# A change to a kernel

A Trainium2 kernel in Tile. Each change is traced through the code before it is run; then its result is given, and at the end why.

## The inputs

From the reference program:

~~~python
D_MODEL = 2048
BATCH = 1
SEQ = 512
DEPTH = 1
N_META = 16
EXPAND = 2
D_MIX = EXPAND * D_MODEL
D_CONV_BR = D_MIX // 2
D_SSD = D_MIX - D_CONV_BR
SSD_HEAD_DIM = 64
SSD_HEADS = D_SSD // SSD_HEAD_DIM
SSD_GROUPS = 8
SSD_HEADS_PER_GROUP = SSD_HEADS // SSD_GROUPS
SSD_STATE = 128
SSD_CONV_WIDTH = 4
SSD_CHUNK = 128
D_XBC = D_SSD + 2 * SSD_GROUPS * SSD_STATE
CONF_WIDTH = 31
D_IN_PROJ = 3 * D_CONV_BR + D_SSD + D_XBC + SSD_HEADS
EPS = 1e-5
kernel_name = "hymba_conformer_ssd_hybrid"
_first_inputs = setup_inputs
_narrow_inputs = setup_inputs
~~~

The reference program's inputs, by name, type and shape:

~~~text
x: float32 [1, 512, 2048]
meta_tokens: float32 [16, 2048]
norm_w: float32 [1, 2048]
w_in: float32 [1, 2048, 12320]
conf_dw_w: float32 [1, 31, 2048]
conf_dw_b: float32 [1, 2048]
conf_ln_g: float32 [1, 2048]
conf_ln_b: float32 [1, 2048]
ssd_conv_w: float32 [1, 4, 4096]
ssd_conv_b: float32 [1, 4096]
dt_bias: float32 [1, 32]
A_log: float32 [1, 32]
D_skip: float32 [1, 32]
ssd_norm_w: float32 [1, 2048]
w_out: float32 [1, 4096, 2048]
final_norm_w: float32 [2048]
~~~

## The kernel

This version passes the check below. Parts that the changes do not touch are left out, as marked.

~~~python
from contextlib import ExitStack
import concourse.bass as bass
import concourse.tile as tile
from concourse import mybir
from concourse.masks import make_identity
from concourse._compat import with_exitstack
F32 = mybir.dt.float32
F32R = mybir.dt.float32r
I32 = mybir.dt.int32
BF16 = mybir.dt.bfloat16
AF = mybir.ActivationFunctionType
ALU = mybir.AluOpType
PSUM = bass.MemoryType.PSUM
DRAM = bass.MemoryType.DRAM
P = 128
D = 2048
KT = D // P
SEQ = 512
META = 16
L = SEQ + META
NA = META + 2 * P
NB = 2 * P
HALVES = ((0, NA), (NA, NB))
GROUPS = 8
HPG = 4
HEADS = GROUPS * HPG
PD = 64
CONVW = 31
EPS = 1e-5
C_VAL, C_GATE, C_SILU, C_Z, C_XS, C_B, C_C, C_DT = (
    0, 2048, 4096, 6144, 8192, 10240, 11264, 12288)
C_END = 12320
DT0 = C_END - P
DTP = C_DT - DT0
NCH = 5
EARLY = 100000
WARM = 84
LAG = 3
class Weights:
    def __init__(self, tc, pool, sources, ahead):
        self.tc, self.nc, self.pool = tc, tc.nc, pool
        self.sources, self.ahead = sources, ahead
        self.ready, self.emitted, self.taken = [], 0, 0
    def load(self, i):
        src = self.sources[i]
        n = src.shape[1]
        raw = self.pool.tile([P, 1024], F32, tag="wraw", bufs=3, name=f"wraw{i}")
        self.nc.sync.dma_start(raw.rearrange("p (k c) -> p k c", k=n), src)
        return raw, n
    def split(self, i, raw, n, engine, parts=1):
        nc = self.nc
        hi = self.pool.tile([P, 1024], F32R, tag="whi", bufs=3, name=f"whi{i}")
        lo = self.pool.tile([P, 1024], F32R, tag="wlo", bufs=3, name=f"wlo{i}")
        for q in range(parts):
            c = slice(q * 1024 // parts, (q + 1) * 1024 // parts)
            nc.scalar.copy(hi[:, c], raw[:, c])
            engine.tensor_sub(lo[:, c], raw[:, c], hi[:, c].bitcast(F32))
        self.ready.append((hi.rearrange("p (k c) -> p k c", k=n),
                           lo.rearrange("p (k c) -> p k c", k=n)))
        self.emitted = i + 1
    def prime(self, count):
        for i in range(self.emitted, min(count, len(self.sources))):
            with self.tc.high_priority(offset=EARLY):
                raw, n = self.load(i)
                self.split(i, raw, n, self.nc.vector)
    def next(self):
        self.prime(self.taken + 1 + self.ahead)
        self.taken += 1
        return self.ready.pop(0)
@with_exitstack
def kernel_body(
# ... lines 72 to 75 left out
    norm_w: bass.AP,
    w_in: bass.AP,
    conf_dw_w: bass.AP,
    conf_dw_b: bass.AP,
# ... lines 80 to 86 left out
    ssd_norm_w: bass.AP,
    w_out: bass.AP,
    final_norm_w: bass.AP,
    out: bass.AP,
):
    nc = tc.nc
    V, S, G, T = nc.vector, nc.scalar, nc.gpsimd, nc.tensor
    def early(offset=2000):
        return tc.high_priority(offset=offset)
    def chan_units(c0):
        return [w_in[0, h * 1024:(h + 1) * 1024, c0:c0 + P].rearrange("(k p) c -> p k c", p=P)
                for h in range(2)]
    def z_units(c0):
        return [w_in[0, q * 512:(q + 1) * 512, c0:c0 + 2 * P].rearrange("(k p) c -> p k c", p=P)
                for q in range(4)]
    KORDER = list(range(16, 32)) + list(range(16))
    def out_units(cb):
        return [w_out[0, KORDER[2 * i] * P:(KORDER[2 * i] + 2) * P,
                      cb * 512:(cb + 1) * 512].rearrange("(k p) c -> p k c", p=P)
                for i in range(16)]
    plan = [("dt", 0)]
    for g in range(GROUPS):
        plan += [("xs", 2 * g), ("xs", 2 * g + 1), ("B", g), ("C", g),
                 ("pair", 2 * g), ("z", g), ("pair", 2 * g + 1)]
    plan += [("cs", j) for j in range(KT)]
    sources = []
    for kind, j in plan:
        if kind == "dt":
            sources += chan_units(DT0)
        elif kind == "xs":
            sources += chan_units(C_XS + P * j)
        elif kind == "B":
            sources += chan_units(C_B + P * j)
        elif kind == "C":
            sources += chan_units(C_C + P * j)
        elif kind == "pair":
            sources += chan_units(C_GATE + P * j) + chan_units(C_VAL + P * j)
        elif kind == "z":
            sources += z_units(C_Z + 2 * P * j)
        else:
            sources += chan_units(C_SILU + P * j)
    for cb in range(4):
        sources += out_units(cb)
    ctx.enter_context(tc.manual_schedule(engines={mybir.EngineType.PE}))
    cp = ctx.enter_context(tc.tile_pool(name="cp", bufs=1, side="left"))
    hnp = ctx.enter_context(tc.tile_pool(name="hnp", bufs=1, side="left"))
    wp = ctx.enter_context(tc.tile_pool(name="wp", bufs=1, side="left"))
    cvp = ctx.enter_context(tc.tile_pool(name="cvp", bufs=1, side="left"))
    dr = ctx.enter_context(tc.tile_pool(name="dr", bufs=1, space=DRAM))
    mmp = ctx.enter_context(tc.tile_pool(name="mmp", bufs=4, space=PSUM))
    smp = ctx.enter_context(tc.tile_pool(name="smp", bufs=4, space=PSUM))
    def mm_bank(name):
        return mmp.tile([P, 512], F32, tag="mm", name=name)
    def sm_bank(name):
        return smp.tile([P, 512], F32, tag="sm", name=name)
    stream = Weights(tc, wp, sources, ahead=3)
    def rsqrt(dst, v, tmp_pool, n, tag):
        y = tmp_pool.tile([P, n], F32, tag=tag + "y", name=tag + "y")
        t = tmp_pool.tile([P, n], F32, tag=tag + "t", name=tag + "t")
        V.tensor_scalar(y.bitcast(I32), v.bitcast(I32), 1, None, op0=ALU.arith_shift_right)
        V.tensor_scalar(y.bitcast(I32), y.bitcast(I32), -1, 0x5F3759DF,
                        op0=ALU.mult, op1=ALU.add)
        for step in range(3):
            V.tensor_mul(t, y, y)
            V.scalar_tensor_tensor(t, t, -0.5, v, op0=ALU.mult, op1=ALU.mult)
            V.scalar_tensor_tensor(dst if step == 2 else y, t, 1.5, y,
                                   op0=ALU.add, op1=ALU.mult)
    ap_stack = ExitStack()
    ap = ap_stack.enter_context(tc.tile_pool(name="ap", bufs=1, side="right"))
    def sqrt_rsqrt(dst, v, root, tmp_pool, n, tag):
        y = tmp_pool.tile([P, n], F32, tag=tag + "y", name=tag + "y")
        t = tmp_pool.tile([P, n], F32, tag=tag + "t", name=tag + "t")
        V.reciprocal(y, root)
        V.tensor_mul(t, y, y)
        V.scalar_tensor_tensor(t, t, -0.5, v, op0=ALU.mult, op1=ALU.mult)
        V.scalar_tensor_tensor(dst, t, 1.5, y, op0=ALU.add, op1=ALU.mult)
    ident = cp.tile([P, P], F32, name="ident")
    make_identity(nc, ident)
    ones = cp.tile([P, P], F32, name="ones")
    G.memset(ones, 1.0)
    tri = ap.tile([P, P], F32, name="tri")
    G.affine_select(tri, ones, pattern=[[1, P]], compare_op=ALU.is_ge, fill=0.0,
                    base=0, channel_multiplier=-1)
    strict = ap.tile([P, P], F32, name="strict")
    G.affine_select(strict, ones, pattern=[[-1, P]], compare_op=ALU.is_ge, fill=0.0,
                    base=-1, channel_multiplier=1)
    m16 = ap.tile([P, 1], F32, name="m16")
    G.affine_select(m16, ones[:, 0:1], pattern=[[0, 1]], compare_op=ALU.is_ge, fill=0.0,
                    base=META - 1, channel_multiplier=-1)
    avg = cp.tile([P, P], F32, name="avg")
    G.memset(avg, 1.0 / D)
    eps = cp.tile([P, 1], F32, name="eps")
    G.memset(eps, EPS)
    cw = ap.tile([P, CONVW * KT], F32, name="cw")
    scw = ap.tile([P, P], F32, name="scw")
    prm = cp.tile([P, 96], F32, name="prm")
    DWB, LNG, LNB, SCB, SNW = 0, 16, 32, 48, 80
    hnh, hnl = [], []
    dtt = ap.tile([P, NCH, HEADS], F32, name="dtt")
    acum = ap.tile([P, NCH, HEADS], F32, name="acum")
    expa = ap.tile([P, NCH, HEADS], F32, name="expa")
    dts = ap.tile([P, NCH, HEADS], F32, name="dts")
    dec = ap.tile([P, NCH, HEADS], F32, name="dec")
    dskip = ap.tile([P, HEADS], F32, name="dskip")
    bias_b = ap.tile([P, HEADS], F32, name="bias_b")
    a_b = ap.tile([P, HEADS], F32, name="a_b")
    acum_d = dr.tile([P, P], F32, name="acum_d")
    yssd_d = dr.tile([KT, P, SEQ], F32, name="yssd_d")
    with tc.tile_pool(name="st", bufs=1, side="right") as st:
        xm = st.tile([META, D], F32, name="xm")
        xt = [st.tile([P, D], F32, name=f"xt{i}") for i in range(4)]
        nwr = st.tile([KT, P], F32, name="nwr")
        pr = st.tile([96, P], F32, name="pr")
        scwr = st.tile([P, P], F32, name="scwr")
        cwr = st.tile([124, 4, P], F32, name="cwr")
        nw = st.tile([P, KT], F32, name="nw")
        warm = st.tile([P, 1], F32, name="warm")
        junk = st.tile([P, D], BF16, name="junk")
        junk2 = st.tile([P, D], BF16, name="junk2")
        ss = st.tile([P, 8], F32, name="ss")
        var = st.tile([P, 5], F32, name="var")
        root = st.tile([P, 5], F32, name="root")
        rs = st.tile([P, 5], F32, name="rs")
        for k in range(KT):
            hnh.append(hnp.tile([P, L], F32R, tag="hn", bufs=2 * KT, name=f"hnh{k}"))
            hnl.append(hnp.tile([P, L], F32R, tag="hn", bufs=2 * KT, name=f"hnl{k}"))
        H, Q3 = D // 2, 3 * D // 4
        def square_act(i, t, rows):
            S.activation(junk[:rows, :t.shape[1]], t, AF.Square, accum_out=ss[:rows, i:i + 1])
        def square_dve(i, t, rows):
            V.tensor_tensor_reduce(out=junk2[:rows, :t.shape[1]], in0=t, in1=t, scale=1.0,
                                   scalar=0.0, op0=ALU.mult, op1=ALU.add,
                                   accum_out=ss[:rows, i:i + 1])
        def rstd_of(i, n):
            c = slice(i, i + n)
            S.activation(root[:, c], ss[:, c], AF.Sqrt, bias=eps, scale=1.0 / D)
            V.tensor_scalar(var[:, c], ss[:, c], 1.0 / D, EPS, op0=ALU.mult, op1=ALU.add)
            sqrt_rsqrt(rs[:, c], var[:, c], root[:, c], st, n, f"sr{i}")
        def scale(engine, t, c0, n, i, rows=P):
            engine.tensor_scalar(t[:, c0:c0 + n], t[:, c0:c0 + n], rs[:rows, i:i + 1], None,
                                 op0=ALU.mult)
        def fill(bank, k, c0, n):
            hi, lo = hnh[k], hnl[k]
            S.activation(hi[:, c0:c0 + n], bank[:, :n], AF.Copy, scale=nw[:, k:k + 1])
            V.scalar_tensor_tensor(lo[:, c0:c0 + n], bank[:, :n], nw[:, k:k + 1],
                                   hi[:, c0:c0 + n].bitcast(F32),
                                   op0=ALU.mult, op1=ALU.subtract)
        def tok_a(k):
            ks = slice(k * P, (k + 1) * P)
            b = sm_bank(f"hta{k}")
            T.transpose(b[:, META:META + P], xt[0][:, ks], ident)
            T.transpose(b[:, META + P:NA], xt[1][:, ks], ident)
            T.transpose(b[:, 0:META], xm[:, ks], ident[:META, :META])
            fill(b, k, 0, NA)
        def tok_b(k):
            ks = slice(k * P, (k + 1) * P)
            b = sm_bank(f"htb{k}")
            T.transpose(b[:, 0:P], xt[2][:, ks], ident)
            T.transpose(b[:, P:2 * P], xt[3][:, ks], ident)
            fill(b, k, NA, NB)
        def three(o, hi, lo, kk, c0, n, first, last):
            T.matmul(o, hi, hnh[kk][:, c0:c0 + n], start=first, stop=False)
            T.matmul(o, hi, hnl[kk][:, c0:c0 + n], start=False, stop=False)
            T.matmul(o, lo, hnh[kk][:, c0:c0 + n], start=False, stop=last)
        dt_banks = [mm_bank(f"dt_{h}") for h in range(2)]
        def dt_step(h, k):
            hi, lo = stream.ready[k // 8]
            c0, n = HALVES[h]
            three(dt_banks[h][:, :n], hi[:, k % 8], lo[:, k % 8], k, c0, n, k == 0, k == KT - 1)
        ENG = mybir.EngineType
        with tc.manual_schedule(engines={ENG.SP, ENG.Activation, ENG.DVE, ENG.Pool}):
            nc.sync.dma_start(xm, meta_tokens)
            nc.sync.dma_start(xt[0], x[0, 0:P])
            nc.sync.dma_start(xt[1][:, :H], x[0, P:2 * P, :H])
            nc.sync.dma_start(xt[1][:, H:], x[0, P:2 * P, H:])
            nc.sync.dma_start(nwr, norm_w[0].rearrange("(j p) -> j p", p=P))
            u0 = stream.load(0)
            u1 = stream.load(1)
            nc.sync.dma_start(xt[2], x[0, 2 * P:3 * P])
            nc.sync.dma_start(xt[3], x[0, 3 * P:4 * P])
            u2 = stream.load(2)
            for r0, src in ((0, conf_dw_b), (16, conf_ln_g), (32, conf_ln_b), (48, ssd_conv_b),
                            (80, ssd_norm_w)):
                n = src.shape[1] // P
                G.dma_start(pr[r0:r0 + n], src[0].rearrange("(j p) -> j p", p=P))
            G.dma_start(scwr, ssd_conv_w[0].rearrange("k (j p) -> (k j) p", p=P))
            V.memset(ss, 0.0)
            S.activation(warm, eps, AF.Sqrt)
            pw = mm_bank("pw")
            pn = sm_bank("pn")
            for i in range(WARM):
                T.transpose(pw[:, 0:P], ident, ident)
            T.transpose(pn[:, 0:KT], nwr, ident[:KT, :KT])
            square_dve(0, xm, META)
            square_act(1, xt[0], P)
            square_act(5, xt[1][:, :H], P)
            rstd_of(0, 2)
            square_act(6, xt[1][:, H:], P)
            scale(V, xm, 0, D, 0, META)
            scale(V, xt[0], 0, H, 1)
            V.tensor_add(ss[:, 2:3], ss[:, 5:6], ss[:, 6:7])
            rstd_of(2, 1)
            scale(V, xt[1], 0, 512, 2)
            S.copy(nw, pn[:, 0:KT])
            stream.split(0, *u0, G, parts=2)
            def late_params():
                G.dma_start(bias_b, dt_bias.to_broadcast([P, HEADS]))
                G.dma_start(a_b, A_log.to_broadcast([P, HEADS]))
                G.dma_start(dskip, D_skip.to_broadcast([P, HEADS]))
                G.dma_start(cwr, conf_dw_w[0].rearrange("k (j p) -> (k j) p", p=P)
                            .rearrange("(q r) p -> r q p", q=4))
            extra = {
                0: lambda: scale(V, xt[1], 512, 512, 2),
                1: lambda: scale(V, xt[0], H, 512, 1),
                2: lambda: stream.split(1, *u1, G),
                3: lambda: scale(V, xt[1], H, 512, 2),
                4: lambda: square_act(5, xt[2][:, :H], P),
                5: lambda: scale(V, xt[0], Q3, 512, 1),
                6: lambda: square_act(6, xt[2][:, H:], P),
                7: lambda: scale(V, xt[1], Q3, 512, 2),
                8: lambda: square_act(7, xt[3][:, :H], P),
                9: lambda: V.tensor_add(ss[:, 3:4], ss[:, 5:6], ss[:, 6:7]),
                10: lambda: (square_act(6, xt[3][:, H:], P), rstd_of(3, 1)),
                11: lambda: scale(V, xt[2], 0, H, 3),
                12: lambda: V.tensor_add(ss[:, 4:5], ss[:, 6:7], ss[:, 7:8]),
                13: lambda: rstd_of(4, 1),
                14: lambda: (scale(V, xt[3], 0, 512, 4), scale(G, xt[3], 512, 512, 4),
                             scale(G, xt[3], H, 512, 4), scale(G, xt[3], Q3, 512, 4)),
                15: lambda: scale(V, xt[2], H, 512, 3),
            }
            for k in range(KT):
                tok_a(k)
                extra[k]()
                if k == 2:
                    late_params()
                if k >= LAG:
                    dt_step(0, k - LAG)
            extra = {
                4: lambda: scale(V, xt[2], Q3, 512, 3),
                8: lambda: stream.split(2, *u2, G),
            }
            for k in range(KT):
                tok_b(k)
                extra.get(k, lambda: None)()
                if k < LAG:
                    dt_step(0, KT - LAG + k)
                else:
                    dt_step(1, k - LAG)
            for k in range(KT - LAG, KT):
                dt_step(1, k)
        stream.next()
        stream.next()
        pp = sm_bank("pp")
        T.transpose(pp[:, 0:96], pr, ident[:96, :96])
        V.tensor_copy(prm, pp[:, 0:96])
        pp2 = sm_bank("pp2")
        T.transpose(pp2[:, 0:P], scwr, ident)
        V.tensor_copy(scw, pp2[:, 0:P])
        pp3 = sm_bank("pp3")
        for q in range(4):
            T.transpose(pp3[:, q * 124:(q + 1) * 124], cwr[:, q], ident[:124, :124])
        V.tensor_scalar(cw, pp3[:, 0:496], 0.5, None, op0=ALU.mult)
        side_work = []
        def tick():
            if side_work:
                try:
                    next(side_work[0])
                except StopIteration:
                    side_work.pop(0)
        def drain():
            while side_work:
                tick()
        def chan_tile(name, halves):
            banks = [mm_bank(f"{name}_{h}") for h in range(len(halves))]
            for u in range(2):
                hi, lo = stream.next()
                for h, (c0, n) in enumerate(halves):
                    for k in range(8):
                        three(banks[h][:, :n], hi[:, k], lo[:, k], 8 * u + k, c0, n,
                              u == 0 and k == 0, u == 1 and k == 7)
                    tick()
            return banks
    starts = [0] + [META + P * c for c in range(4)]
    cv = [None] * KT
    csum = cvp.tile([P, SEQ], F32, tag="cv", bufs=KT + 1, name="csum")
    with tc.tile_pool(name="sp", bufs=1, side="right") as sp:
        def xbc_tile(name, jx, halves=HALVES):
            banks = chan_tile(name, halves)
            pad = sp.tile([P, 3 + L], F32, tag="xpad", bufs=2, name=f"{name}p")
            G.memset(pad[:, 0:3], 0.0)
            with early():
                for (c0, n), b in zip(halves, banks):
                    S.copy(pad[:, 3 + c0:3 + c0 + n], b[:, :n])
            o = sp.tile([P, L], F32, tag="xact", bufs=4, name=f"{name}a")
            f = halves[0][0] and META
            V.tensor_scalar(o[:, f:], pad[:, f:L], scw[:, jx:jx + 1],
                            prm[:, SCB + jx:SCB + jx + 1], op0=ALU.mult, op1=ALU.add)
            for k in range(1, 4):
                V.scalar_tensor_tensor(o[:, f:], pad[:, k + f:k + L],
                                       scw[:, 32 * k + jx:32 * k + jx + 1], o[:, f:],
                                       op0=ALU.mult, op1=ALU.add)
            S.activation(o[:, f:], o[:, f:], AF.Silu)
            return o
        def pair(j):
            gb = chan_tile(f"gt{j}", HALVES)
            th = sp.tile([P, L], F32, tag="th", bufs=1, name=f"th{j}")
            with early():
                for (c0, n), b in zip(HALVES, gb):
                    S.activation(th[:, c0:c0 + n], b[:, :n], AF.Tanh, scale=0.5)
            vb = chan_tile(f"vl{j}", HALVES)
            ub = sp.tile([P, 14 + L], F32, tag="ub", bufs=2, name=f"ub{j}")
            G.memset(ub[:, 0:14], 0.0)
            with early():
                for (c0, n), b in zip(HALVES, vb):
                    V.scalar_tensor_tensor(ub[:, 14 + c0:14 + c0 + n], th[:, c0:c0 + n], 1.0,
                                           b[:, :n], op0=ALU.add, op1=ALU.mult)
            o = cvp.tile([P, SEQ], F32, tag="cv", bufs=KT + 1, name=f"cv{j}")
            V.tensor_scalar(o, ub[:, 0:SEQ], cw[:, j:j + 1], prm[:, DWB + j:DWB + j + 1],
                            op0=ALU.mult, op1=ALU.add)
            for k in range(1, CONVW):
                V.scalar_tensor_tensor(o, ub[:, k:k + SEQ], cw[:, KT * k + j:KT * k + j + 1], o,
                                       op0=ALU.mult, op1=ALU.add)
            cv[j] = o
            if j == 1:
                G.tensor_add(csum, cv[0], cv[1])
            elif j > 1:
                G.tensor_add(csum, csum, o)
        def z_block(g):
            banks = [mm_bank(f"z{g}_{t}") for t in range(4)]
            for u in range(4):
                hi, lo = stream.next()
                for t in range(4):
                    c0 = META + t * P
                    for k in range(4):
                        kk = 4 * u + k
                        first, last = u == 0 and k == 0, u == 3 and k == 3
                        o = banks[t][:, 0:2 * P]
                        T.matmul(o, hnh[kk][:, c0:c0 + P], hi[:, k], start=first, stop=False)
                        T.matmul(o, hnh[kk][:, c0:c0 + P], lo[:, k], start=False, stop=False)
                        T.matmul(o, hnl[kk][:, c0:c0 + P], hi[:, k], start=False, stop=last)
                    if t % 2:
                        tick()
            zs = sp.tile([P, 4, 2 * P], F32, tag="zs", bufs=1, name=f"zs{g}")
            with early():
                for t in range(4):
                    S.activation(zs[:, t], banks[t][:, 0:2 * P], AF.Silu)
            return zs
        def heads(ap, c, g):
            return ap[:, c, HPG * g:HPG * (g + 1)].unsqueeze(2).broadcast_to([P, HPG, PD])
        def hp(ap):
            return ap.rearrange("p (r e) -> p r e", r=HPG)
        def load_abc(g):
            abc = sp.tile([P, 4, HPG * P], F32, tag="abc", bufs=1, name=f"abc{g}")
            nc.sync.dma_start(
                abc, acum_d.rearrange("(o c h) q -> o c h q", o=1, c=4)[:, :, HPG * g:HPG * (g + 1)]
                .rearrange("o c h q -> o c (h q)").to_broadcast([P, 4, HPG * P]))
            return abc
        def ssd(g, abc, xs0, xs1, Bt, Ct, zbox):
            def x_tok(c):
                b = sm_bank(f"xk{g}_{c}")
                for i, xs in enumerate((xs0, xs1)):
                    T.transpose(b[:, i * P:(i + 1) * P], xs[:, starts[c]:starts[c] + P], ident)
                return hp(b[:, 0:2 * P])
            vt = sp.tile([P, 4, 2 * P], F32, tag="vt", bufs=1, name=f"vt{g}")
            xdt, xds, em, prev = {}, {}, {}, {}
            def spread_x(c):
                b = x_tok(c)
                with early():
                    if c < 4:
                        xds[c] = sp.tile([P, 2 * P], F32, tag="xds", bufs=2, name=f"xds{g}_{c}")
                        V.tensor_tensor(hp(xds[c]), b, heads(dts, c, g), ALU.mult)
                    if c > 0:
                        xdt[c] = sp.tile([P, 2 * P], F32, tag="xdt", bufs=3, name=f"xdt{g}_{c}")
# ... lines 460 to 464 left out
            def decay(c):
                with early():
                    e = sp.tile([P, HPG, P], F32, tag="e", bufs=3, name=f"e{g}_{c}")
                    for r in range(HPG):
                        h = HPG * g + r
                        V.tensor_scalar(e[:, r], abc[:, c - 1, r * P:(r + 1) * P],
                                        acum[:, c, h:h + 1], 0.0, op0=ALU.subtract, op1=ALU.min)
                    S.activation(e, e, AF.Exp)
                    V.tensor_tensor(e, e, cbm[:, c - 1].unsqueeze(1).broadcast_to([P, HPG, P]),
                                    ALU.mult)
                em[c] = e
            def state(c):
                b = sm_bank(f"st{g}_{c}")
                T.matmul(b[:, 0:2 * P], btok[:, c * P:(c + 1) * P], xds[c], start=True, stop=True)
                with early():
                    prev[c] = sp.tile([P, 2 * P], F32, tag="prev", bufs=4, name=f"prev{g}_{c}")
                    if c == 0:
                        S.copy(prev[c], b[:, 0:2 * P])
                    else:
                        V.tensor_tensor(hp(prev[c]), hp(prev[c - 1]), heads(dec, c, g), ALU.mult)
                        V.tensor_add(prev[c], prev[c], b[:, 0:2 * P])
            def chunk_y(c):
# ... lines 487 to 493 left out
                with early():
                    V.tensor_add(y, y, yp[:, 0:2 * P])
                    t = sp.tile([P, 2 * P], F32, tag="yt", bufs=2, name=f"yo{g}_{c}")
# ... lines 497 to 501 left out
            btok = sp.tile([P, 4 * P], F32, tag="btok", bufs=1, name=f"btok{g}")
# ... lines 503 to 512 left out
            cbm = sp.tile([P, 4, P], F32, tag="cbm", bufs=1, name=f"cbm{g}")
# ... lines 514 to 544 left out
            while not zbox:
                yield
            zs = zbox[0]
            ssq = sp.tile([P, 4], F32, tag="ssq", bufs=2, name=f"ssq{g}")
            rst = sp.tile([P, 4], F32, tag="rst", bufs=2, name=f"rst{g}")
            with early():
                for c in range(4):
                    V.tensor_mul(vt[:, c], vt[:, c], zs[:, c])
                    sqs = sp.tile([P, 2 * P], F32, tag="yt", bufs=2, name=f"sqs{g}_{c}")
                    S.activation(sqs, vt[:, c], AF.Square, accum_out=ssq[:, c:c + 1])
                V.tensor_scalar(ssq, ssq, 1.0 / (2 * P), EPS, op0=ALU.mult, op1=ALU.add)
                rsqrt(rst, ssq, sp, 4, "gn")
                for c in range(4):
                    V.tensor_scalar(vt[:, c], vt[:, c], rst[:, c:c + 1], None, op0=ALU.mult)
            for _ in range(7):
                yield
            for i in range(2):
                j = 2 * g + i
                yb = sm_bank(f"yt{g}_{i}")
                for c in range(4):
                    T.transpose(yb[:, c * P:(c + 1) * P], vt[:, c, i * P:(i + 1) * P], ident)
                with early():
                    yo = sp.tile([P, SEQ], F32, tag="yo", bufs=2, name=f"yout{j}")
                    S.activation(yo, yb, AF.Copy, scale=prm[:, SNW + j:SNW + j + 1])
                    nc.sync.dma_start(yssd_d[j], yo)
                yield
        def step_sizes():
            n = NCH * HEADS
            t0 = sp.tile([P, 3, NCH, HEADS], F32, tag="e", bufs=3, name="dtw0")
            t1 = sp.tile([P, 3, NCH, HEADS], F32, tag="e", bufs=3, name="dtw1")
            v, u, s = t0[:, 0], t0[:, 1], t0[:, 2]
            s2, dA = t1[:, 0], t1[:, 1]
            flat = "p c h -> p (c h)"
            yield
            tb = [sm_bank("dtb0"), sm_bank("dtb1")]
            for c in range(NCH):
                T.transpose(tb[c // 4][:, (c % 4) * P:(c % 4 + 1) * P],
                            dtr[:, starts[c]:starts[c] + P], ident)
            V.tensor_tensor(v[:, 0:4], tb[0].rearrange("p (c n) -> p c n", c=4)[:, :, DTP:P],
                            bias_b.unsqueeze(1).broadcast_to([P, 4, HEADS]), ALU.add)
            V.tensor_tensor(v[:, 4], tb[1][:, DTP:P], bias_b, ALU.add)
            S.activation(u, v, AF.Abs)
            S.activation(u, u, AF.Exp, scale=-1.0)
            V.tensor_scalar(s, u, 2.0, None, op0=ALU.add)
            V.reciprocal(s, s)
            V.tensor_mul(s, s, u)
            V.tensor_mul(s2, s, s)
            V.tensor_scalar(u, s2, 2.0 / 17.0, 2.0 / 15.0, op0=ALU.mult, op1=ALU.add)
            for q in (13, 11, 9, 7, 5, 3, 1):
                V.tensor_mul(u, u, s2)
                V.tensor_scalar(u, u, 2.0 / q, None, op0=ALU.add)
            V.tensor_mul(u, u, s)
            V.scalar_tensor_tensor(dtt, v, 0.0, u, op0=ALU.max, op1=ALU.add)
            V.tensor_scalar(dtt[:, 0], dtt[:, 0], m16, None, op0=ALU.mult)
            tc.keep_in_program_order(S.activation(a_b, a_b, AF.Exp))
            V.tensor_tensor(dA, dtt, a_b.unsqueeze(1).broadcast_to([P, NCH, HEADS]), ALU.mult)
            V.tensor_scalar(dA, dA, -1.0, None, op0=ALU.mult)
            for _ in range(5):
                yield
            dAf = dA.rearrange(flat)
            pa = sm_bank("pa")
            T.matmul(pa[:, 0:n], tri, dAf, start=True, stop=True)
            T.matmul(pa[:, n:2 * n], strict, dAf, start=True, stop=True)
            T.matmul(pa[:, 2 * n:3 * n], ones, dAf, start=True, stop=True)
            V.tensor_copy(acum.rearrange(flat), pa[:, 0:n])
            S.activation(expa.rearrange(flat), pa[:, 0:n], AF.Exp)
            S.activation(dts.rearrange(flat), pa[:, n:2 * n], AF.Exp)
            S.activation(dec.rearrange(flat), pa[:, 2 * n:3 * n], AF.Exp)
            V.tensor_mul(dts, dts, dtt)
            yield
            pt = sm_bank("pt")
            T.transpose(pt[:, 0:P], acum[:, 1:5].rearrange(flat), ident)
            act = t1[:, 2].rearrange(flat)[:, 0:P]
            V.tensor_copy(act, pt[:, 0:P])
            nc.sync.dma_start(acum_d, act)
        dtr = sp.tile([P, L], F32, tag="th", bufs=1, name="dtr")
        for (c0, n), b in zip(HALVES, dt_banks):
            S.copy(dtr[:, c0:c0 + n], b[:, :n])
        side_work.append(step_sizes())
        for g in range(GROUPS):
            xs0 = xbc_tile(f"xa{g}", 2 * g)
            xs1 = xbc_tile(f"xb{g}", 2 * g + 1)
            Bt = xbc_tile(f"B{g}", 16 + g)
            drain()
            abc = load_abc(g)
            Ct = xbc_tile(f"C{g}", 24 + g, ((META - 4, NA - META + 4), (NA, NB)))
            zbox = []
            side_work.append(ssd(g, abc, xs0, xs1, Bt, Ct, zbox))
            pair(2 * g)
            zbox.append(z_block(g))
            pair(2 * g + 1)
            drain()
    ap_stack.close()
    ysp = ctx.enter_context(tc.tile_pool(name="ysp", bufs=1, side="right"))
    raw = [None] * 32
    yhi, ylo = {}, {}
    def split_y(k):
        hi = hnp.tile([P, L], F32R, tag="hn", bufs=2 * KT, name=f"yh{k}")[:, 0:SEQ]
        S.copy(hi, raw[k])
        if k >= 16:
            lo = ysp.tile([P, SEQ], F32R, tag="ys", bufs=KT + 1, name=f"yl{k}")
        else:
            lo = cvp.tile([P, SEQ], F32R, tag="cv", bufs=KT + 1, name=f"yl{k}")
        V.tensor_sub(lo, raw[k], hi.bitcast(F32))
        yhi[k], ylo[k] = hi, lo
    with tc.tile_pool(name="lp", bufs=1, side="right") as lp:
        for j in range(KT):
            t = ysp.tile([P, SEQ], F32, tag="ys", bufs=KT + 1, name=f"ysr{j}")
            nc.sync.dma_start(t, yssd_d[j])
            raw[16 + j] = t
        paths = {}
        def layer_norm():
            for _ in range(7):
                yield
            mp = sm_bank("mean")
            T.matmul(mp, avg, csum, start=True, stop=True)
            mean = lp.tile([P, SEQ], F32, tag="lb", bufs=2, name="mean_s")
            S.copy(mean, mp)
            qsum = lp.tile([P, SEQ], F32, name="qsum")
            for j in range(KT):
# ... lines 665 to 667 left out
                else:
                    sq = lp.tile([P, SEQ], F32, tag="lsq", bufs=2, name=f"lsq{j}")
# ... lines 670 to 677 left out
            lv = lp.tile([P, 4], F32, name="lv")
            V.tensor_scalar(lv, vp[:, 0:4], EPS, None, op0=ALU.add)
            lr = lp.tile([P, 4], F32, name="lr")
            rsqrt(lr, lv, lp, 4, "ln")
            dg = lp.tile([P, 4, P], F32, tag="lsq", bufs=2, name="dg")
# ... lines 683 to 687 left out
            rstd = lp.tile([P, SEQ], F32, tag="lb", bufs=2, name="rstd_s")
# ... lines 689 to 698 left out
        for j in range(KT):
            b = chan_tile(f"cs{j}", ((META, SEQ),))[0]
            cs = lp.tile([P, SEQ], F32, tag="cs", bufs=10, name=f"css{j}")
# ... lines 702 to 708 left out
    fp = ctx.enter_context(tc.tile_pool(name="fp", bufs=1, side="right"))
    hs = []
    fss = fp.tile([P, 4, 4], F32, name="fss")
    fpart = fp.tile([P, 4], F32, name="fpart")
    fw = fp.tile([P, D], F32, name="fw")
    nc.sync.dma_start(fw, final_norm_w.rearrange("(o c) -> o c", o=1).to_broadcast([P, D]))
    for cb in range(4):
        cs = slice(cb * 512, (cb + 1) * 512)
        if cb < 3:
            ht = fp.tile([P, 4, 512], F32, tag="h", bufs=3, name=f"h{cb}")
# ... lines 719 to 721 left out
        held = []
# ... lines 723 to 740 left out
        if cb == 3:
            h = []
            for t in range(4):
                ht = hnp.tile([P, L], F32, tag="hn", bufs=2 * KT, name=f"h3_{t}")[:, 0:512]
# ... lines 745 to 748 left out
            warm = fp.tile([P, 1], F32, name="warm")
            S.activation(warm, fpart[:, 0:1], AF.Sqrt)
        hs.append(h)
        for t in range(4):
            with early():
                V.tensor_add(h[t], h[t], banks[t])
                sq = fp.tile([P, 512], F32, tag="fsq", bufs=1, name=f"fsq{cb}_{t}")
                S.activation(sq, h[t], AF.Square, accum_out=fss[:, t, cb:cb + 1])
            (V if cb == 3 else G).tensor_mul(h[t], h[t], fw[:, cs])
            if cb == 3:
                fv = fp.tile([P, 1], F32, tag="fv", bufs=2, name=f"fv{t}")
                fr = fp.tile([P, 1], F32, tag="fr", bufs=2, name=f"fr{t}")
                ft = fp.tile([P, 1], F32, tag="ft", bufs=2, name=f"ft{t}")
# ... lines 762 to 772 left out
_INS = ["x", "meta_tokens", "norm_w", "w_in", "conf_dw_w", "conf_dw_b", "conf_ln_g", "conf_ln_b",
        "ssd_conv_w", "ssd_conv_b", "dt_bias", "A_log", "D_skip", "ssd_norm_w", "w_out",
        "final_norm_w"]
_OUTS = [((1, 512, 2048), "float32")]
def kernel(**inputs):
# ... lines 778 to 784 left out
    for name in _INS:
        a = _np.ascontiguousarray(inputs[name])
        arrays[f"in_{name}_dram"] = a
        args.append(nc.dram_tensor(f"in_{name}_dram", a.shape, _mybir.dt.from_np(a.dtype),
                                   kind="ExternalInput").ap())
    for i, (shape, dtype) in enumerate(_OUTS):
        dt = _mybir.dt.from_np(_np.dtype(dtype))
        args.append(nc.dram_tensor(f"out_{i}_dram", shape, dt, kind="ExternalOutput").ap())
# ... lines 793 to 798 left out
~~~

## The check

Each version is built for the chip and then run in the instruction-level simulator with its race detector on. The run must end, and the outputs must be finite and agree with the reference within bounds. A version can fail by a data race, a semaphore race, a deadlock, NaN or inf, wrong values, a read of memory that it has not written, or a refusal by the build. The simulator fills memory that was never written with NaN and refuses most reads of bytes that still belong to an earlier tile. Tile gives a tile its slot at its first write; tiles of one tag take their slots in the order in which the code first writes them, while other ready work may be reordered; a deadlock over slots is found when the kernel is built.

## Change 1, to the kernel above

~~~diff
--- before.py
+++ after.py
@@ -29,9 +29,8 @@
 EPS = 1e-5
 C_VAL, C_GATE, C_SILU, C_Z, C_XS, C_B, C_C, C_DT = (
     0, 2048, 4096, 6144, 8192, 10240, 11264, 12288)
-C_END = 12320
-DT0 = C_END - P
-DTP = C_DT - DT0
+ZW = 2 * P
+ZD = ZW + HEADS
 NCH = 5
 EARLY = 100000
 WARM = 84
@@ -42,21 +41,24 @@
         self.sources, self.ahead = sources, ahead
         self.ready, self.emitted, self.taken = [], 0, 0
     def load(self, i):
-        src = self.sources[i]
-        n = src.shape[1]
-        raw = self.pool.tile([P, 1024], F32, tag="wraw", bufs=3, name=f"wraw{i}")
-        self.nc.sync.dma_start(raw.rearrange("p (k c) -> p k c", k=n), src)
-        return raw, n
-    def split(self, i, raw, n, engine, parts=1):
-        nc = self.nc
-        hi = self.pool.tile([P, 1024], F32R, tag="whi", bufs=3, name=f"whi{i}")
-        lo = self.pool.tile([P, 1024], F32R, tag="wlo", bufs=3, name=f"wlo{i}")
+        k, pieces = self.sources[i]
+        n = sum(p.shape[2] for p in pieces)
+        raw = self.pool.tile([P, 1024], F32, tag="wraw", bufs=3, name=f"wraw{i}")[:, :k * n]
+        view, c0 = raw.rearrange("p (k c) -> p k c", k=k), 0
+        for p in pieces:
+            self.nc.sync.dma_start(view[:, :, c0:c0 + p.shape[2]], p)
+            c0 += p.shape[2]
+        return raw, k
+    def split(self, i, raw, k, engine, parts=1):
+        nc, n = self.nc, raw.shape[1]
+        hi = self.pool.tile([P, 1024], F32R, tag="whi", bufs=3, name=f"whi{i}")[:, :n]
+        lo = self.pool.tile([P, 1024], F32R, tag="wlo", bufs=3, name=f"wlo{i}")[:, :n]
         for q in range(parts):
-            c = slice(q * 1024 // parts, (q + 1) * 1024 // parts)
+            c = slice(q * n // parts, (q + 1) * n // parts)
             nc.scalar.copy(hi[:, c], raw[:, c])
             engine.tensor_sub(lo[:, c], raw[:, c], hi[:, c].bitcast(F32))
-        self.ready.append((hi.rearrange("p (k c) -> p k c", k=n),
-                           lo.rearrange("p (k c) -> p k c", k=n)))
+        self.ready.append((hi.rearrange("p (k c) -> p k c", k=k),
+                           lo.rearrange("p (k c) -> p k c", k=k)))
         self.emitted = i + 1
     def prime(self, count):
         for i in range(self.emitted, min(count, len(self.sources))):
@@ -93,38 +95,29 @@
     V, S, G, T = nc.vector, nc.scalar, nc.gpsimd, nc.tensor
     def early(offset=2000):
         return tc.high_priority(offset=offset)
+    def rows(w, r0, k, c0, n):
+        return w[0, r0:r0 + k * P, c0:c0 + n].rearrange("(k p) c -> p k c", p=P)
     def chan_units(c0):
-        return [w_in[0, h * 1024:(h + 1) * 1024, c0:c0 + P].rearrange("(k p) c -> p k c", p=P)
-                for h in range(2)]
+        return [(8, [rows(w_in, h * 1024, 8, c0, P)]) for h in range(2)]
     def z_units(c0):
-        return [w_in[0, q * 512:(q + 1) * 512, c0:c0 + 2 * P].rearrange("(k p) c -> p k c", p=P)
-                for q in range(4)]
+        return [(4, [rows(w_in, q * 512, 4, c0, ZW)]) for q in range(4)]
+    def first_units():
+        return [(2, [rows(w_in, q * 256, 2, C_Z, ZW), rows(w_in, q * 256, 2, C_DT, HEADS)])
+                for q in range(8)]
     KORDER = list(range(16, 32)) + list(range(16))
     def out_units(cb):
-        return [w_out[0, KORDER[2 * i] * P:(KORDER[2 * i] + 2) * P,
-                      cb * 512:(cb + 1) * 512].rearrange("(k p) c -> p k c", p=P)
-                for i in range(16)]
-    plan = [("dt", 0)]
+        return [(2, [rows(w_out, KORDER[2 * i] * P, 2, cb * 512, 512)]) for i in range(16)]
+    sources = first_units() + first_units()
     for g in range(GROUPS):
-        plan += [("xs", 2 * g), ("xs", 2 * g + 1), ("B", g), ("C", g),
-                 ("pair", 2 * g), ("z", g), ("pair", 2 * g + 1)]
-    plan += [("cs", j) for j in range(KT)]
-    sources = []
-    for kind, j in plan:
-        if kind == "dt":
-            sources += chan_units(DT0)
-        elif kind == "xs":
-            sources += chan_units(C_XS + P * j)
-        elif kind == "B":
-            sources += chan_units(C_B + P * j)
-        elif kind == "C":
-            sources += chan_units(C_C + P * j)
-        elif kind == "pair":
-            sources += chan_units(C_GATE + P * j) + chan_units(C_VAL + P * j)
-        elif kind == "z":
-            sources += z_units(C_Z + 2 * P * j)
-        else:
-            sources += chan_units(C_SILU + P * j)
+        for c0 in (C_XS + ZW * g, C_XS + ZW * g + P, C_B + P * g, C_C + P * g,
+                   C_GATE + ZW * g, C_VAL + ZW * g):
+            sources += chan_units(c0)
+        if g:
+            sources += z_units(C_Z + ZW * g)
+        for c0 in (C_GATE + ZW * g + P, C_VAL + ZW * g + P):
+            sources += chan_units(c0)
+    for j in range(KT):
+        sources += chan_units(C_SILU + P * j)
     for cb in range(4):
         sources += out_units(cb)
     ctx.enter_context(tc.manual_schedule(engines={mybir.EngineType.PE}))
@@ -192,6 +185,7 @@
     a_b = ap.tile([P, HEADS], F32, name="a_b")
     acum_d = dr.tile([P, P], F32, name="acum_d")
     yssd_d = dr.tile([KT, P, SEQ], F32, name="yssd_d")
+    starts = [0] + [META + P * c for c in range(4)]
     with tc.tile_pool(name="st", bufs=1, side="right") as st:
         xm = st.tile([META, D], F32, name="xm")
         xt = [st.tile([P, D], F32, name=f"xt{i}") for i in range(4)]
@@ -248,11 +242,19 @@
             T.matmul(o, hi, hnh[kk][:, c0:c0 + n], start=first, stop=False)
             T.matmul(o, hi, hnl[kk][:, c0:c0 + n], start=False, stop=False)
             T.matmul(o, lo, hnh[kk][:, c0:c0 + n], start=False, stop=last)
-        dt_banks = [mm_bank(f"dt_{h}") for h in range(2)]
-        def dt_step(h, k):
-            hi, lo = stream.ready[k // 8]
-            c0, n = HALVES[h]
-            three(dt_banks[h][:, :n], hi[:, k % 8], lo[:, k % 8], k, c0, n, k == 0, k == KT - 1)
+        zb = {}
+        def z_step(c, k):
+            hi, lo = stream.ready[k // 2 + 8 * (c > 2)]
+            hi, lo = hi[:, k % 2], lo[:, k % 2]
+            if c == 0:
+                o, hi, lo = zb[c][:, 0:HEADS], hi[:, ZW:], lo[:, ZW:]
+            else:
+                o = zb[c][:, 0:ZD]
+            c0 = starts[c]
+            first, last = k == 0, k == KT - 1
+            T.matmul(o, hnh[k][:, c0:c0 + P], hi, start=first, stop=False)
+            T.matmul(o, hnh[k][:, c0:c0 + P], lo, start=False, stop=False)
+            T.matmul(o, hnl[k][:, c0:c0 + P], hi, start=False, stop=last)
         ENG = mybir.EngineType
         with tc.manual_schedule(engines={ENG.SP, ENG.Activation, ENG.DVE, ENG.Pool}):
             nc.sync.dma_start(xm, meta_tokens)
@@ -260,11 +262,14 @@
             nc.sync.dma_start(xt[1][:, :H], x[0, P:2 * P, :H])
             nc.sync.dma_start(xt[1][:, H:], x[0, P:2 * P, H:])
             nc.sync.dma_start(nwr, norm_w[0].rearrange("(j p) -> j p", p=P))
-            u0 = stream.load(0)
-            u1 = stream.load(1)
+            units = {0: stream.load(0), 1: stream.load(1)}
             nc.sync.dma_start(xt[2], x[0, 2 * P:3 * P])
+            units[2] = stream.load(2)
             nc.sync.dma_start(xt[3], x[0, 3 * P:4 * P])
-            u2 = stream.load(2)
+            def split_unit(u, engine):
+                stream.split(u, *units.pop(u), engine)
+                if u + 3 < 16:
+                    units[u + 3] = stream.load(u + 3)
             for r0, src in ((0, conf_dw_b), (16, conf_ln_g), (32, conf_ln_b), (48, ssd_conv_b),
                             (80, ssd_norm_w)):
                 n = src.shape[1] // P
@@ -282,60 +287,63 @@
             square_act(5, xt[1][:, :H], P)
             rstd_of(0, 2)
             square_act(6, xt[1][:, H:], P)
-            scale(V, xm, 0, D, 0, META)
-            scale(V, xt[0], 0, H, 1)
+            scale(V, xm, 0, 256, 0, META)
+            S.copy(nw, pn[:, 0:KT])
+            scale(V, xt[0], 0, 256, 1)
             V.tensor_add(ss[:, 2:3], ss[:, 5:6], ss[:, 6:7])
             rstd_of(2, 1)
-            scale(V, xt[1], 0, 512, 2)
-            S.copy(nw, pn[:, 0:KT])
-            stream.split(0, *u0, G, parts=2)
+            scale(V, xt[1], 0, 256, 2)
+            split_unit(0, G)
+            zb.update({c: mm_bank(f"z0_{c}") for c in range(3)})
             def late_params():
                 G.dma_start(bias_b, dt_bias.to_broadcast([P, HEADS]))
                 G.dma_start(a_b, A_log.to_broadcast([P, HEADS]))
                 G.dma_start(dskip, D_skip.to_broadcast([P, HEADS]))
                 G.dma_start(cwr, conf_dw_w[0].rearrange("k (j p) -> (k j) p", p=P)
                             .rearrange("(q r) p -> r q p", q=4))
+            def scales(c0, n, last=2):
+                scale(V, xm, c0, n, 0, META)
+                scale(V, xt[0], c0, n, 1)
+                scale(V, xt[1], c0, n, 2)
             extra = {
-                0: lambda: scale(V, xt[1], 512, 512, 2),
-                1: lambda: scale(V, xt[0], H, 512, 1),
-                2: lambda: stream.split(1, *u1, G),
-                3: lambda: scale(V, xt[1], H, 512, 2),
-                4: lambda: square_act(5, xt[2][:, :H], P),
-                5: lambda: scale(V, xt[0], Q3, 512, 1),
-                6: lambda: square_act(6, xt[2][:, H:], P),
-                7: lambda: scale(V, xt[1], Q3, 512, 2),
-                8: lambda: square_act(7, xt[3][:, :H], P),
-                9: lambda: V.tensor_add(ss[:, 3:4], ss[:, 5:6], ss[:, 6:7]),
-                10: lambda: (square_act(6, xt[3][:, H:], P), rstd_of(3, 1)),
+                0: lambda: scales(256, 256),
+                1: lambda: scales(512, 512),
+                2: lambda: square_act(5, xt[2][:, :H], P),
+                3: lambda: square_act(6, xt[2][:, H:], P),
+                4: lambda: scales(H, 512),
+                5: lambda: V.tensor_add(ss[:, 3:4], ss[:, 5:6], ss[:, 6:7]),
+                6: lambda: (square_act(5, xt[3][:, :H], P), rstd_of(3, 1)),
+                7: lambda: square_act(7, xt[3][:, H:], P),
+                8: lambda: scales(Q3, 512),
+                9: lambda: V.tensor_add(ss[:, 4:5], ss[:, 5:6], ss[:, 7:8]),
+                10: lambda: (rstd_of(4, 1), scale(G, xt[3], 0, H, 4), scale(G, xt[3], H, H, 4)),
                 11: lambda: scale(V, xt[2], 0, H, 3),
-                12: lambda: V.tensor_add(ss[:, 4:5], ss[:, 6:7], ss[:, 7:8]),
-                13: lambda: rstd_of(4, 1),
-                14: lambda: (scale(V, xt[3], 0, 512, 4), scale(G, xt[3], 512, 512, 4),
-                             scale(G, xt[3], H, 512, 4), scale(G, xt[3], Q3, 512, 4)),
-                15: lambda: scale(V, xt[2], H, 512, 3),
+                12: lambda: (scale(V, xt[2], H, H, 3), late_params()),
             }
             for k in range(KT):
                 tok_a(k)
-                extra[k]()
-                if k == 2:
-                    late_params()
+                extra.get(k, lambda: None)()
+                if k % 2 == 0 and k // 2 + 1 < 8:
+                    split_unit(k // 2 + 1, G if k < 6 else V)
                 if k >= LAG:
-                    dt_step(0, k - LAG)
-            extra = {
-                4: lambda: scale(V, xt[2], Q3, 512, 3),
-                8: lambda: stream.split(2, *u2, G),
-            }
+                    for c in range(3):
+                        z_step(c, k - LAG)
+                if k >= 13:
+                    tok_b(k - 13)
+            for k in range(KT - LAG, KT):
+                tok_b(k - 10)
+                for c in range(3):
+                    z_step(c, k)
+            zb.update({c: mm_bank(f"z0_{c}") for c in (3, 4)})
+            split_unit(8, V)
             for k in range(KT):
-                tok_b(k)
-                extra.get(k, lambda: None)()
-                if k < LAG:
-                    dt_step(0, KT - LAG + k)
-                else:
-                    dt_step(1, k - LAG)
-            for k in range(KT - LAG, KT):
-                dt_step(1, k)
-        stream.next()
-        stream.next()
+                if k % 2 == 0 and k // 2 + 9 < 16:
+                    split_unit(k // 2 + 9, G if k % 4 else V)
+                if k + 6 < KT:
+                    tok_b(k + 6)
+                for c in (3, 4):
+                    z_step(c, k)
+        stream.ready, stream.taken = [], 16
         pp = sm_bank("pp")
         T.transpose(pp[:, 0:96], pr, ident[:96, :96])
         V.tensor_copy(prm, pp[:, 0:96])
@@ -366,7 +374,6 @@
                               u == 0 and k == 0, u == 1 and k == 7)
                     tick()
             return banks
-    starts = [0] + [META + P * c for c in range(4)]
     cv = [None] * KT
     csum = cvp.tile([P, SEQ], F32, tag="cv", bufs=KT + 1, name="csum")
     with tc.tile_pool(name="sp", bufs=1, side="right") as sp:
@@ -575,14 +582,9 @@
             v, u, s = t0[:, 0], t0[:, 1], t0[:, 2]
             s2, dA = t1[:, 0], t1[:, 1]
             flat = "p c h -> p (c h)"
-            yield
-            tb = [sm_bank("dtb0"), sm_bank("dtb1")]
             for c in range(NCH):
-                T.transpose(tb[c // 4][:, (c % 4) * P:(c % 4 + 1) * P],
-                            dtr[:, starts[c]:starts[c] + P], ident)
-            V.tensor_tensor(v[:, 0:4], tb[0].rearrange("p (c n) -> p c n", c=4)[:, :, DTP:P],
-                            bias_b.unsqueeze(1).broadcast_to([P, 4, HEADS]), ALU.add)
-            V.tensor_tensor(v[:, 4], tb[1][:, DTP:P], bias_b, ALU.add)
+                V.tensor_tensor(v[:, c], zb[c][:, ZW:ZD] if c else zb[c][:, 0:HEADS], bias_b,
+                                ALU.add)
             S.activation(u, v, AF.Abs)
             S.activation(u, u, AF.Exp, scale=-1.0)
             V.tensor_scalar(s, u, 2.0, None, op0=ALU.add)
@@ -617,9 +619,10 @@
             act = t1[:, 2].rearrange(flat)[:, 0:P]
             V.tensor_copy(act, pt[:, 0:P])
             nc.sync.dma_start(acum_d, act)
-        dtr = sp.tile([P, L], F32, tag="th", bufs=1, name="dtr")
-        for (c0, n), b in zip(HALVES, dt_banks):
-            S.copy(dtr[:, c0:c0 + n], b[:, :n])
+        zs0 = sp.tile([P, 4, ZW], F32, tag="zs", bufs=1, name="zs0")
+        with early():
+            for c in range(1, 5):
+                S.activation(zs0[:, c - 1], zb[c][:, 0:ZW], AF.Silu)
         side_work.append(step_sizes())
         for g in range(GROUPS):
             xs0 = xbc_tile(f"xa{g}", 2 * g)
@@ -631,9 +634,10 @@
             zbox = []
             side_work.append(ssd(g, abc, xs0, xs1, Bt, Ct, zbox))
             pair(2 * g)
-            zbox.append(z_block(g))
+            zbox.append(z_block(g) if g else zs0)
             pair(2 * g + 1)
-            drain()
+            if g:
+                drain()
     ap_stack.close()
     ysp = ctx.enter_context(tc.tile_pool(name="ysp", bufs=1, side="right"))
     raw = [None] * 32
~~~

### Trace

1. Hunks in order.
 - Constants: `C_END`, `DT0`, `DTP` go; `ZW`=256 and `ZD`=288 arrive.
 - `Weights.load`/`split`: sources become `(k, pieces)`, tags `wraw`/`whi`/`wlo` (3 slots each), widths `k*n`.
 - Unit builders: 16 first units of shape 2 x 288; z units skipped for g=0.
 - `starts` moves above the `st` pool.
 - `dt_step` becomes `z_step`, on banks `zb[0..4]`, tag `mm`.
 - Prologue: new loads, `split_unit`, new scales, squares and `tok_a`/`tok_b`/`z_step` order.
 - Stream reset to `taken = 16`.
 - `step_sizes` reads `zb` directly; `dtr` goes; `zs0` is written from `zb[1..4]`.
 - The group loop uses `zs0` and does not drain at the end of g=0.

2. Unit shapes. A first unit has k=2 and pieces 256 and 32 wide: 2*288 = 576 columns of 1024. `view[:, :, 0:256]` and `view[:, :, 256:288]` cover it. `split` takes n=576 from `raw.shape[1]`. `C_DT`+32 = 12320 is the end of `w_in`. Channel units give 8*128, z units 4*256 and output units 2*512, each 1024. No byte that is read lacks a writer.

3. Weight slots. Does `whi`, with 3 slots, stall? At k=6 unit 4 is split and takes unit 1's slot, last read by `z_step(c, 3)`, issued in the same trip. Those matmuls need `hnh[3]`, filled earlier. At k=12 unit 7 takes unit 4's slot, last read at `z_step(c, 9)`, same trip. Unit 8 takes unit 5's, already read. In the second loop, k=4 splits unit 11 into unit 8's slot, last read at k=1. `wraw` is reloaded with u+3 only after split u. No cycle comes from the weights.

4. Scaling. Columns 0-256 are scaled before the loop, 256-512 at k=0 (needed by `tok_a(2)`), 512-1024 at k=1 (needed at 4), H..1536 at k=4 (needed at 8), Q3.. at k=8 (needed at 12). `xt[2]` is scaled at 11 and 12 and `xt[3]` at 10, before `tok_b(0)` at k=13. `ss` column 5 is rewritten at k=6, after the add at k=5. The argument `last` is unused. These values are in order.

5. Token columns. `z_step(c, k)` for c=0,1,2 reads columns 0, 16 and 144 onward, at most 272 = NA, so `tok_a` suffices. c=3,4 read 272..528, filled by `tok_b`: 0-2 in trips 13-15, 3-5 in the tail, k+6 in the last loop. Every k is filled before use.

6. Matmul legality. Output is 288 or 32 fp32 columns, within one 2 KiB bank. Each `zb[c]` holds one accumulation group with `start` at k=0, so no other group's flag clears its bits; the Trainium skill's PSUM page makes that clear a bank-wide one. Operands are F32R halves as in `z_block`. Closed.

7. Bank count for tag `mm`. `mmp` keeps `bufs=4` and `smp` keeps `bufs=4`: 4+4 = 8 banks, all that a partition has on the PSUM page. First writes in code order are:
 - `pw`, slot 0, warm-up transposes, no reader.
 - `z0_0`, `z0_1`, `z0_2`, slots 1, 2, 3, by `z_step(0..2, 0)` at k=3.
 - `z0_3`, by `z_step(3, 0)`: `pw` is over, so slot 0.
 - `z0_4`, by `z_step(4, 0)`: a fifth live bank in four slots.

8. Can one of the four be released before `z_step(4, 0)`? `z0_0` is read by `V.tensor_tensor(v[:, c], ... zb[c][:, 0:HEADS], bias_b, ...)` in `step_sizes`. `z0_1` and `z0_2` are read there too and by `S.activation(zs0[:, c - 1], zb[c][:, 0:ZW], AF.Silu)`. `z0_3` has the same readers and is itself unfinished, as `z_step(3, 1)` comes after `z_step(4, 0)`. Nothing inside the manual block copies out any `zb`. So a slot opens only after a DVE read written after the block.

9. Can that read go ahead of PE? PE is under `manual_schedule` for the whole kernel, so its order is fixed: `z_step(4, 0)`, then `tok_b(7)`, `z_step(3, 1)` and on. Inside the block DVE and ACT are manual as well. Their remaining block work includes `fill` for `tok_b(7)` through `tok_b(15)`, each waiting on a transpose that follows `z_step(4, 0)`. The `step_sizes` reads are written after all those fills.
 The likely cycle is: `z0_4`'s first write waits for `z0_0`'s slot; that waits for the DVE add; the add is written after `fill` of `tok_b(7)`; that fill waits for PE, standing at `z_step(4, 0)`.

10. Could a later, non-manual DVE or ACT instruction be hoisted into the manual section? That is scheduler behaviour the printed lines do not settle. The destinations are a further obstacle: `v` lies in `t0`, pool `sp`, opened on the right side after `st` closes. `xt[2]` and `xt[3]` in `st` are still read by later transposes. The hoist remains the sole way out, and `early()` covers only the silus, not the `step_sizes` adds that every `zb` also needs before release.

11. Old code for comparison: `pw`, `dt_0` and `dt_1` made three banks in four slots, and their copies after the block never had to precede block work. The new count exceeds the pool by one live bank.

12. Remaining places. After the reset, `emitted`=16 and `taken`=16 agree, and `next` primes units 16 on. With `if g: drain()`, g=1's `xa1` may wait for `xs0` readers in the unfinished generator. PE needs only pads and banks until the `drain()` before `load_abc(1)`: `xa1` and `xb1` fill the two pads, so their banks free, and B1's banks can wait full. `abc` and `vt` are rewritten only after that drain. Part of `ssd` is left out, so its tick count is not judged. `zs` has one slot, and g=1's `zs` comes after the same drain.

13. Weighing. Shapes, columns, scaling and weight slots hold. The fault met first is the fifth live `mm` bank: `z0_4` needs a slot whose readers come after work that waits on PE. A slot deadlock, found when the kernel is built, is the forecast; the residual doubt is only whether the scheduler may lift later DVE reads into the manual block.

Verdict before the run: it deadlocks (chance of passing: 10 in 100).

### Result

The version deadlocked.

~~~text
DeadlockException: Deadlock detected!
Tile z0_4_672 (needed by I-695, InstMatmult from kernel.py::255) is waiting for a slot of tag 'mm' of pool 'mmp' (bufs=4); all of that tag's slots are held by z0_0_307, z0_1_308, z0_2_309, z0_3_671.
Tile wraw13_713 (needed by I-714, InstDMACopy from kernel.py::49) is waiting for a slot of tag 'wraw' of pool 'wp' (bufs=3); all of that tag's slots are held by wraw10_557, wraw11_677, wraw12_684.
If the tiles on a line above must be live at the same time, raise bufs= for their tag or give some of them another tag.
  line 797, in kernel: with _tile.TileContext(nc) as tc:
~~~

## Trying a fix

Steps 7 to 9 already found this fault: `z0_4_672`, first written by I-695, is the fifth live bank, while `z0_0_307`, `z0_1_308`, `z0_2_309` and `z0_3_671` hold the four `mm` slots. The wait of `wraw13_713` at I-714 follows from it, since `split_unit(10, G)` stands behind the fill of `tok_b(7)`.

~~~diff
--- before.py
+++ after.py
@@ -335,5 +335,5 @@
                 for c in range(3):
                     z_step(c, k)
-            zb.update({c: mm_bank(f"z0_{c}") for c in (3, 4)})
+            zb.update({3: mm_bank("z0_3"), 4: sm_bank("z0_4")})
             split_unit(8, V)
             for k in range(KT):
~~~

`z0_4` takes an `sm` slot, freed by earlier fills, and three slots remain for `tok_b(7)` to `tok_b(15)` and the `pp` banks. PSUM stays at eight banks. `xa0_0` then waits for a `z0` bank, but its readers are unscheduled-by-hand DVE and ACT work that needs no later PE instruction. The risk left is a second fault behind this one, above all in the ticks of group 0, where `ssd` is partly left out. Chance of passing: 77 in 100.

The patched version passed the check.

The pass confirms that moving `z0_4` to `sm` breaks the cycle and that the `wraw13` wait went with it; no second fault showed in the left-out part of `ssd`. It says nothing of a chip, where the patched version was not run. The patch cures the fault and adds no order by hand. It gives up one of four `sm` slots until the reads of `z0_4` after the block.

## Why change 1 failed

The deciding rule is that the live tiles of a tag may not exceed `bufs` when every slot's release needs a read that waits, through its data, its pool or its engine's order, for work that waits on the waiting write. Here that work waits through PE's order: the reads after the block write tiles of `sp`, which by default wait for all users of the released `st`, and among those users are the transposes of `tok_b(7)`, which stand behind `z_step(4, 0)`. The message shows all the slots held, and the code gives the lifetimes. Before the change, three `mm` banks in four slots protected these lines: no matmul in the block needed a slot that only a read after the block could free.

On a chip. The build stops while the instructions are being ordered, so no program exists and nothing reaches a chip.

The trace in hindsight. The forecast was right, and steps 7 to 9 decided it. Step 10 left open whether later reads could be lifted into the manual block, and did not settle how `sp` tiles overlap `st`; the failing build shows that no such lift rescued it. Step 3 found no cycle in the weight slots, and the patched version bears that out: it passed with the weight code untouched. Step 12 did not judge the tick count of `ssd`; the patched version passed with that part as it stands.

To carry over. When a change keeps tiles live across a manually ordered block, count the live tiles per tag against `bufs`. Where they exceed it, check that for at least one held slot all the releasing reads can come, in their engines' order and behind all that they wait for themselves (data, slots, released pools under their output tiles), before any work that waits on the waiting write, through its data or through its engine's order.
